# A change to a kernel

A Trainium2 kernel in Tile for eight cores. Each change is traced through the code before it is run; then its result is given, and at the end why.

## The inputs

From the reference program:

~~~python
D_MODEL = 2048
BATCH = 1
SEQ = 512
DEPTH = 1
D_MIX = D_MODEL
M_WIDTH = D_MIX // 2
M_HEADS = 4
M_HEAD_V = M_WIDTH // M_HEADS
M_HEAD_QK = M_HEAD_V // 2
M_CONV = 4
M_CHUNK = 64
S5_CH = D_MIX - M_WIDTH
S5_GROUP_CH = 16
S5_GROUPS = S5_CH // S5_GROUP_CH
S5_STATE = 64
D_FF = 5504
F_CONV = 3
EPS = 1e-6
C_XM = M_WIDTH
C_V = M_WIDTH
C_O = M_WIDTH
C_I = M_HEADS
C_F = M_HEADS
C_U = S5_CH
IN_COLS = C_XM + C_V + C_O + C_I + C_F + C_U
SPLITS = (C_XM, C_XM + C_V, C_XM + C_V + C_O, C_XM + C_V + C_O + C_I, C_XM + C_V + C_O + C_I + C_F)
kernel_name = "hybrid_mlstm_s5_convffn"
f32 = jnp.float32
_first_inputs = setup_float32
_narrow_inputs = setup_float32
~~~

The reference program's inputs, by name, type and shape, before any split over the cores:

~~~text
x: bfloat16 [1, 512, 2048]
norm_mix_g: bfloat16 [1, 2048]
w_in: bfloat16 [1, 2048, 4104]
m_conv_w: bfloat16 [1, 4, 1024]
m_conv_b: bfloat16 [1, 1024]
w_q: bfloat16 [1, 4, 256, 128]
w_k: bfloat16 [1, 4, 256, 128]
m_i_bias: bfloat16 [1, 4]
m_f_bias: bfloat16 [1, 4]
m_head_g: bfloat16 [1, 1024]
m_skip: bfloat16 [1, 1024]
s5_a_re: bfloat16 [1, 64, 64]
s5_a_im: bfloat16 [1, 64, 64]
s5_log_dt: bfloat16 [1, 64]
s5_b_re: bfloat16 [1, 64, 64, 16]
s5_b_im: bfloat16 [1, 64, 64, 16]
s5_c_re: bfloat16 [1, 64, 16, 64]
s5_c_im: bfloat16 [1, 64, 16, 64]
s5_d: bfloat16 [1, 1024]
s5_w_glu: bfloat16 [1, 1024, 1024]
s5_b_glu: bfloat16 [1, 1024]
w_out: bfloat16 [1, 2048, 2048]
norm_ffn_g: bfloat16 [1, 2048]
w_gate: bfloat16 [1, 2048, 5504]
w_val: bfloat16 [1, 2048, 5504]
f_conv_w: bfloat16 [1, 3, 5504]
f_conv_b: bfloat16 [1, 5504]
w_down: bfloat16 [1, 5504, 2048]
norm_final_g: bfloat16 [2048]
~~~

## The kernel

This version passes the check below. Parts that the changes do not touch are left out, as marked.

~~~python
import math
import concourse.bass as bass
from concourse import mybir
G8 = [list(range(8))]
AF = mybir.ActivationFunctionType
OP = mybir.AluOpType
BF = mybir.dt.bfloat16
F32 = mybir.dt.float32
I32 = mybir.dt.int32
EIGHT = ("core_a", "core_b", "hbm")
HEAD = ("core_a", "core_b")
NH = 2
TH = 256
KC = 8
NCH = TH // KC
FJ = 5
FR = 48
NP = 9 + 65 + 1
def input_shard_spec():
    return {
        "w_q": (None, HEAD, None, None),
        "w_k": (None, HEAD, None, None),
        "m_i_bias": (None, HEAD),
        "m_f_bias": (None, HEAD),
        "m_head_g": (None, EIGHT),
        "m_skip": (None, EIGHT),
# ... lines 27 to 45 left out
def kernel(tc, ins, outs):
    nc = tc.nc
    out = outs[0]
    V, S, PL, PE, SY = nc.vector, nc.scalar, nc.gpsimd, nc.tensor, nc.sync
    pid = SY.partition_id()
    own = pid
    oth = nc.s_assert_within(
        pid + 1 - 2 * (pid % 2), 0, 7,
        skip_runtime_bounds_check_because="it is the index with its low bit flipped",
    )
    head = V.partition_id() // 2
    from contextlib import ExitStack
    es = ExitStack()
    with es:
# ... lines 60 to 63 left out
        pM = es.enter_context(tc.psum_pool(name="pM", bufs=4))
        pT = es.enter_context(tc.psum_pool(name="pT", bufs=1))
        def T(shape, dt, name, tag=None):
            return cp.tile(shape, dt, name=name, tag=tag or name)
        def W(shape, dt, name, bufs=1):
            return wk.tile(shape, dt, name=name, bufs=bufs)
        def L(shape, dt, name, bufs=2):
            return late[0].tile(shape, dt, name=name, bufs=bufs)
        def accum(name="A"):
            return pA.tile([128, 512], F32, name="A")
        def mix(name="M"):
            return pM.tile([128, 512], F32, name="M")
        def tps(dt=BF):
            return pT.tile([128, 1024 if dt == BF else 512], dt, name="Tp")
        def bc(ap, shape):
            return ap.to_broadcast(shape)
        def gather(dst, src, stream, pat="R p f -> S p R f"):
            with tc.collective(replica_groups=G8, shared_outs=[dst], sems=1, stream=stream) as cc:
                (r,) = cc.sems
                inc = cc.remote_dma_broadcast_einops(dst, src, remote_sem=r, repeat=pat)
                cc.wait_inc(r, inc, acquire=[dst])
        are = T([128, 4], BF, "are")
        aim = T([128, 4], BF, "aim")
        ldt = T([128, 4], BF, "ldt")
        SY.dma_start(out=are[:], in_=ins["s5_a_re"][0].rearrange("(q g) p -> (g p) q", g=2))
        SY.dma_start(out=aim[:], in_=ins["s5_a_im"][0].rearrange("(q g) p -> (g p) q", g=2))
        dview = ins["s5_log_dt"][0].rearrange("(q g) -> g q", g=2)
        for g in range(2):
            SY.dma_start(out=ldt[g * 64:g * 64 + 64, :], in_=dview[g:g + 1, :].partition_broadcast(64))
        xt2 = [T([128, 2, 2048], BF, f"xtok{t}") for t in range(2)]
        xt_tok = [xt2[t // 2][:, t % 2] for t in range(4)]
        xv = ins["x"][0].rearrange("(t p) d -> t p d", p=128)
        SY.dma_start(out=xt_tok[0], in_=xv[0])
        SY.dma_start(out=xt_tok[1], in_=xv[1])
        bre = T([128, 4, 16], BF, "bre")
        bim = T([128, 4, 16], BF, "bim")
        SY.dma_start(out=bre[:], in_=ins["s5_b_re"][0].rearrange("(q g) p c -> (g p) q c", g=2))
        SY.dma_start(out=bim[:], in_=ins["s5_b_im"][0].rearrange("(q g) p c -> (g p) q c", g=2))
        cre = T([128, 64], BF, "cre")
        cim = T([128, 64], BF, "cim")
        SY.dma_start(out=cre[:], in_=ins["s5_c_re"][0].rearrange("g c p -> (g c) p"))
        SY.dma_start(out=cim[:], in_=ins["s5_c_im"][0].rearrange("g c p -> (g c) p"))
        NR = 56
        prm = T([NR, 128], BF, "prm")
        PL.memset(prm[:], 0.0)
        SY.dma_start(out=prm[0:16, :], in_=ins["norm_mix_g"][0].rearrange("(k p) -> k p", p=128))
        SY.dma_start(out=prm[16:18, :], in_=ins["norm_ffn_g"][0].rearrange("(k p) -> k p", p=128))
        SY.dma_start(out=prm[18:22, :], in_=ins["m_conv_w"][0][:, bass.ds(own * 128, 128)])
        SY.dma_start(out=prm[22:26, :], in_=ins["m_conv_w"][0][:, bass.ds(oth * 128, 128)])
        SY.dma_start(out=prm[26:27, :], in_=ins["m_conv_b"][:, bass.ds(own * 128, 128)])
        SY.dma_start(out=prm[27:28, :], in_=ins["m_conv_b"][:, bass.ds(oth * 128, 128)])
        SY.dma_start(out=prm[28:29, :], in_=ins["m_head_g"][:, :])
        SY.dma_start(out=prm[29:30, :], in_=ins["m_skip"][:, :])
        SY.dma_start(out=prm[30:31, :], in_=ins["s5_d"][:, :])
        SY.dma_start(out=prm[31:32, :], in_=ins["s5_b_glu"][:, :])
        for t in range(3):
            SY.dma_start(out=prm[32 + t * 5:37 + t * 5, :], in_=ins["f_conv_w"][0, t, 0:640].rearrange("(j p) -> j p", p=128))
        SY.dma_start(out=prm[47:50, 0:FR], in_=ins["f_conv_w"][0][:, 640:688])
        SY.dma_start(out=prm[50:55, :], in_=ins["f_conv_b"][0, 0:640].rearrange("(j p) -> j p", p=128))
        SY.dma_start(out=prm[55:56, 0:FR], in_=ins["f_conv_b"][:, 640:688])
        ifb = T([128, 2], BF, "ifb")
        SY.dma_start(out=ifb[:, 0:1], in_=ins["m_i_bias"][:, :].partition_broadcast(128))
        SY.dma_start(out=ifb[:, 1:2], in_=ins["m_f_bias"][:, :].partition_broadcast(128))
        gfr = T([128, 256], BF, "gfr")
        wiv = ins["w_in"][0].rearrange("(k p) f -> p k f", p=128)
        wux = T([128, 3, 16, 128], BF, "wux")
        wu = wux[:, 0]
        wxm = [wux[:, 1], wux[:, 2]]
        SY.dma_start(out=wu, in_=wiv[:, :, bass.ds(own * 128 + 3080, 128)])
        SY.dma_start(out=wxm[0], in_=wiv[:, :, bass.ds(own * 128, 128)])
        SY.dma_start(out=wxm[1], in_=wiv[:, :, bass.ds(oth * 128, 128)])
        wv = T([128, 16, 264], BF, "wv")
        SY.dma_start(out=wv[:, :, 0:128], in_=wiv[:, :, bass.ds(own * 128 + 1024, 128)])
        SY.dma_start(out=wv[:, :, 128:256], in_=wiv[:, :, bass.ds(oth * 128 + 1024, 128)])
        SY.dma_start(out=wv[:, :, 256:264], in_=wiv[:, :, 3072:3080])
        wqk = T([128, 2, 2, 128], BF, "wqk")
        for i, nm in enumerate(("w_q", "w_k")):
            for b, r in enumerate((own, oth)):
                SY.dma_start(out=wqk[:, i, b, :], in_=ins[nm][0, 0][bass.ds((r % 2) * 128, 128), :])
        wo = T([128, 16, 128], BF, "wo")
        SY.dma_start(out=wo[:], in_=wiv[:, :, bass.ds(own * 128 + 2048, 128)])
        SY.dma_start(out=xt_tok[2], in_=xv[2])
        SY.dma_start(out=xt_tok[3], in_=xv[3])
        wglu = T([128, 8, 128], BF, "wglu")
        SY.dma_start(out=wglu[:], in_=ins["s5_w_glu"][0].rearrange("(k p) f -> p k f", p=128))
        xown = T([128, 4, 256], BF, "xown")
        SY.dma_start(out=xown[:], in_=ins["x"][0].rearrange("(t p) d -> p t d", p=128)[:, :, bass.ds(own * 256, 256)])
        wout = T([128, 16, 256], BF, "wout")
        SY.dma_start(out=wout[:], in_=ins["w_out"][0].rearrange("(k p) f -> p k f", p=128))
        gv = ins["w_gate"][0].rearrange("(k p) f -> p k f", p=128)
# ... lines 154 to 161 left out
        def load_ffn_a():
            SY.dma_start(out=wga[0][:], in_=gv[:, :, 0:256])
            SY.dma_start(out=wla[0][:], in_=lv[:, :, 0:256])
        def load_ffn_b():
            wga[1] = T([128, 16, 384], BF, "wgb", "wux")
            wla[1] = T([128, 16, 384], BF, "wlb", "wv")
            SY.dma_start(out=wga[1][:], in_=gv[:, :, 256:640])
            SY.dma_start(out=wla[1][:], in_=lv[:, :, 256:640])
            SY.dma_start(out=wgr[:, :, 0:48], in_=gv[:, :, 640:688])
            SY.dma_start(out=wgr[:, :, 64:112], in_=lv[:, :, 640:688])
        def load_down():
            for r0, n, tag in ((0, 3, "xtok0"), (3, 3, "xtok1"), (6, 2, "CA")):
                w = T([128, n, FJ, 256], BF, f"wd{r0}", tag)
                for i in range(n):
                    wd[r0 + i] = w[:, i]
                    SY.dma_start(out=w[:, i], in_=dv[r0 + i, 0:640].rearrange("(j p) f -> p j f", p=128))
            wdr[0] = T([FR, 8, 256], BF, "wdr", "wo")
            SY.dma_start(out=wdr[0][:], in_=dv[:, 640:688].rearrange("r p f -> p r f"))
            SY.dma_start(out=gfr[:], in_=ins["norm_final_g"].rearrange("(o f) -> o f", o=1).partition_broadcast(128))
        idf = T([128, 128], F32, "idf")
        PL.memset(idf[:], 1.0)
        PL.affine_select(idf[:], idf[:], pattern=[[-1, 128]], compare_op=OP.is_equal, fill=0.0, base=0, channel_multiplier=1)
        idb = T([128, 128], BF, "idb")
# ... lines 185 to 188 left out
        onf = T([128, 128], F32, "onf")
# ... lines 190 to 196 left out
        mhalf = T([128, 4], F32, "mhalf")
# ... lines 198 to 200 left out
        pp = tps()
        PE.transpose(pp[:, 0:NR], prm[:], idb[0:NR, 0:NR])
        pc = T([128, NR], F32, "pc")
        V.tensor_copy(pc[:], pp[:, 0:NR])
        def col(i):
            return pc[:, i:i + 1]
        stat = T([128, 4, 2], F32, "stat")
        rst = T([128, 4], F32, "rst")
        xT = [T([128, 16, TH], BF, f"xT{h}") for h in range(NH)]
        def norm_x(h):
            for t in (2 * h, 2 * h + 1):
                xx = xt_tok[t]
                j1 = W([128, 1024], BF, "junk1")
                j2 = W([128, 1024], BF, "junk2")
                S.activation(j1[:], xx[:, 0:1024], AF.Square, accum_out=stat[:, t, 0:1])
                V.scalar_tensor_tensor(j2[:], xx[:, 1024:2048], 1.0, xx[:, 1024:2048], op0=OP.mult, op1=OP.mult, accum_out=stat[:, t, 1:2])
                ms = W([128, 1], F32, "ms")
                V.tensor_tensor(ms[:], stat[:, t, 0:1], stat[:, t, 1:2], op=OP.add)
                V.tensor_scalar(ms[:], ms[:], 1.0 / 2048, 1e-6, op0=OP.mult, op1=OP.add)
                PL.tensor_tensor(rst[:, t:t + 1], ms[:], mhalf[:, 0:1], op=OP.pow)
                V.tensor_scalar(xx, xx, rst[:, t:t + 1], None, op0=OP.mult)
            for kk in range(4):
                p = tps()
                pv = p.rearrange("p (k t) -> p k t", k=4)
                for k in range(4):
                    for t in range(2):
                        PE.transpose(pv[:, k, t * 128:t * 128 + 128], xt_tok[2 * h + t][:, (kk * 4 + k) * 128:(kk * 4 + k + 1) * 128], idb[:])
                for k in range(4):
                    d = kk * 4 + k
                    if k % 2:
                        S.activation(xT[h][:, d, :], pv[:, k, :], AF.Identity, scale=col(d))
                    else:
                        V.tensor_scalar(xT[h][:, d, :], pv[:, k, :], col(d), None, op0=OP.mult)
        Kt = T([128, KC, 128], BF, "Kt")
        ET = T([128, KC, 2, 128], BF, "ET")
        CA = T([128, KC, 2, 4, 32], BF, "CA")
        rho0 = T([128, 2, 4, NCH + 1], F32, "rho0")
        trig = T([128, 2, 4, NP], F32, "trig")
        sctx = ExitStack()
        def s5_setup():
            st = sctx.enter_context(tc.sbuf_pool(name="st", bufs=1))
            def X(shape, dt, name):
                return st.tile(shape, dt, name=name)
# ... lines 244 to 250 left out
            MG = 12582912.0
# ... lines 252 to 261 left out
            prod = X([128, 2, 4, NP], F32, "prod")
            V.tensor_tensor(prod[:, 1], bc(xt[:].unsqueeze(2), [128, 4, NP]), bc(mf[:].unsqueeze(1), [128, 4, NP]), op=OP.mult)
            V.tensor_scalar(prod[:, 0], prod[:, 1], 0.25, None, op0=OP.add)
            rnd = X([128, 2, 4, NP], F32, "rnd")
            V.tensor_scalar(rnd[:], prod[:], MG, None, op0=OP.add)
            V.tensor_scalar(rnd[:], rnd[:], -MG, None, op0=OP.add)
            V.tensor_tensor(prod[:], prod[:], rnd[:], op=OP.subtract)
# ... lines 269 to 282 left out
            P = X([128, 2, 4, 9], F32, "P")
# ... lines 284 to 307 left out
            F = X([128, 2, 4, 8], F32, "F")
# ... lines 309 to 318 left out
            E = X([128, KC, 2, 4, 2, 16], BF, "E")
            PL.memset(E[:], 0.0)
            def fj(r):
                return bc(F[:, r].rearrange("p q j -> p j q").unsqueeze(3), [128, KC, 4, 16])
            def bb(b):
                return bc(b[:].unsqueeze(1), [128, KC, 4, 16])
            for eng, ri, (b1, b2), op in ((V, 0, (bre, bim), OP.subtract), (PL, 1, (bim, bre), OP.add)):
# ... lines 326 to 329 left out
                for g in range(2):
                    sl = slice(64 * g, 64 * g + 64)
                    eng.tensor_tensor(E[sl, :, ri, :, g, :], e1[sl], e2[sl], op=op)
            for hh in range(2):
                p = tps()
                pv = p.rearrange("p (j r s) -> p j r s", j=4, r=2)
                for j in range(4):
                    for ri in range(2):
                        PE.transpose(pv[:, j, ri, :], E[:, hh * 4 + j, ri].rearrange("p q g c -> p (q g c)"), idb[:])
                S.copy(ET[:, hh * 4:hh * 4 + 4], pv)
            pi = X([128, 1], I32, "pi")
            PL.iota(pi[:], pattern=[[0, 1]], base=0, channel_multiplier=1)
            V.tensor_scalar(pi[:], pi[:], 4, 1, op0=OP.arith_shift_right, op1=OP.bitwise_and)
            mk = X([128, 2], F32, "mk")
            V.tensor_copy(mk[:, 1:2], pi[:])
            V.tensor_scalar(mk[:, 0:1], mk[:, 1:2], -1.0, 1.0, op0=OP.mult, op1=OP.add)
            Cm = X([128, 2, 2, 64], BF, "Cm")
            for ri, c in enumerate((cre, cim)):
                for g in range(2):
                    V.tensor_scalar(Cm[:, ri, g, :], c[:], mk[:, g:g + 1], None, op0=OP.mult)
            p = tps()
            for ri in range(2):
                PE.transpose(p[:, ri * 128:ri * 128 + 128], Cm[:, ri].rearrange("p g s -> p (g s)"), idb[:])
            CT = X([128, 2, 4, 32], BF, "CT")
            S.copy(CT[:].rearrange("p r q c -> p (r q c)"), p[:, 0:256])
            CTn = X([128, 4, 32], BF, "CTn")
            S.mul(CTn[:], CT[:, 1], -1.0)
            def pw(r):
                return bc(P[:, r, :, 1:9].rearrange("p q t -> p t q").unsqueeze(3), [128, KC, 4, 32])
            def cc_(c):
                return bc(c.unsqueeze(1), [128, KC, 4, 32])
            for eng, ri, (x1, x2) in ((V, 0, (CT[:, 0], CTn[:])), (PL, 1, (CTn[:], CT[:, 0]))):
                c1 = T([128, KC, 4, 32], F32, f"c1{ri}", f"hx{2 * ri}")
                c2 = T([128, KC, 4, 32], F32, f"c2{ri}", f"hx{2 * ri + 1}")
                eng.tensor_tensor(c1[:], pw(0), cc_(x1), op=OP.mult)
                eng.tensor_tensor(c2[:], pw(1), cc_(x2), op=OP.mult)
                eng.tensor_tensor(CA[:, :, ri], c1[:], c2[:], op=OP.add if ri == 0 else OP.subtract)
            PL.memset(Kt[:], 0.0)
            pk = mix()
            for j in range(KC):
                for ri in range(2):
                    for q in range(4):
                        PE.matmul(
                            pk[32 * q:32 * q + 32, j * 32:j * 32 + 32],
                            E[:, j, ri, q].rearrange("p g c -> p (g c)"),
                            CT[:, 0, q, :] if ri == 0 else CTn[:, q, :],
# ... lines 376 to 380 left out
        uP = [T([128, KC, NCH], BF, f"uP{h}") for h in range(NH)]
        xms = T([128, 2, 3 + 512], BF, "xms")
        V.memset(xms[:, :, 0:3], 0.0)
        vv = [T([128, 2, 2, 128], BF, f"vv{h}") for h in range(NH)]
        gts = [T([128, 2, 2, 4], F32, f"gts{h}") for h in range(NH)]
        tho = [T([128, TH], BF, f"tho{h}") for h in range(NH)]
        def proj_u(h):
            p = accum()
            for k in range(16):
                PE.matmul(p[:, 0:TH], wu[:, k, :], xT[h][:, k, :], start=(k == 0), stop=(k == 15))
            S.copy(uP[h][:], p[:, 0:TH].rearrange("p (k s) -> p s k", s=KC))
        def proj_xm(h):
            p = accum()
            for i in range(2):
                for k in range(16):
                    PE.matmul(p[:, i * TH:i * TH + TH], wxm[i][:, k, :], xT[h][:, k, :], start=(k == 0), stop=(k == 15))
            S.copy(xms[:, :, 3 + TH * h:3 + TH * h + TH], p[:].rearrange("p (i t) -> p i t", i=2))
        def proj_v(h):
            for t in range(2):
                p = accum()
                for k in range(16):
                    PE.matmul(p[:, 0:264], xT[h][:, k, t * 128:t * 128 + 128], wv[:, k, :], start=(k == 0), stop=(k == 15))
                S.copy(vv[h][:, t].rearrange("p a b -> p (a b)"), p[:, 0:256])
                S.copy(gts[h][:, t].rearrange("p a b -> p (a b)"), p[:, 256:264])
        def proj_o(h):
            p = accum()
            for k in range(16):
                PE.matmul(p[:, 0:TH], wo[:, k, :], xT[h][:, k, :], start=(k == 0), stop=(k == 15))
            S.activation(tho[h][:], p[:, 0:TH], AF.Tanh, scale=0.5)
# ... lines 410 to 412 left out
        yG, mG, sG = [None] * 2, [None] * 2, [None] * 2
# ... lines 414 to 458 left out
        def glu(h):
            if h == 0:
                V.tensor_scalar(hb[:], col(31), 0.5, None, op0=OP.mult)
            p = accum()
            for r in range(8):
                PE.matmul(p[:, 0:TH], wglu[:, r, :], yG[h][:, r, :], start=(r == 0), stop=(r == 7))
            tg = W([128, TH], F32, "tg")
            S.activation(tg[:], p[:, 0:TH], AF.Tanh, scale=0.5, bias=hb[:])
            yh = W([128, TH], F32, "yh")
            V.tensor_scalar(yh[:], yg[h][:], 0.5, None, op0=OP.mult)
            sm = T([128, TH], BF, f"sm{h}")
            V.scalar_tensor_tensor(sm[:].rearrange("p (k s) -> p s k", s=KC), tg[:].rearrange("p (s k) -> p s k", s=KC), 1.0,
                                   yh[:].rearrange("p (s k) -> p s k", s=KC), op0=OP.add, op1=OP.mult)
            sG[h] = T([128, 8, TH], BF, f"sG{h}", "sG")
            gather(sG[h][:], sm[:], "s")
        dgw = T([128, 2, 4, 128], BF, "dgw")
        hcb = T([128, 2], F32, "hcb")
        gsc = T([128, 2], F32, "gsc")
        ifs = T([128, 2], F32, "ifs")
        def mlstm_setup():
            for i in range(2):
                for t in range(4):
                    V.tensor_scalar(dgw[:, i, t, :], idb[:], col(18 + 4 * i + t), None, op0=OP.mult)
            V.tensor_scalar(hcb[:], pc[:, 26:28], 0.5, None, op0=OP.mult)
            V.tensor_scalar(gsc[:], pc[:, 28:30], 0.5, None, op0=OP.mult)
            V.tensor_copy(ifs[:], ifb[:])
        cc2 = [T([128, 2, TH], BF, f"cc{h}") for h in range(NH)]
# ... lines 486 to 490 left out
        LS = math.log(128.0 ** -0.5)
        def mlstm_conv(h):
            p = mix()
            for i in range(2):
                for t in range(4):
                    PE.matmul(p[:, i * TH:i * TH + TH], dgw[:, i, t, :], xms[:, i, h * TH + t:h * TH + t + TH], start=(t == 0), stop=(t == 3))
            th = W([128, 2, TH], F32, "cth")
            sx = W([128, 2, TH], F32, "csx")
            for i in range(2):
                S.activation(th[:, i], p[:, i * TH:i * TH + TH], AF.Tanh, scale=0.5, bias=hcb[:, i:i + 1])
                V.tensor_scalar(sx[:, i], p[:, i * TH:i * TH + TH], col(26 + i), 0.5, op0=OP.add, op1=OP.mult)
            V.scalar_tensor_tensor(cc2[h][:], th[:], 1.0, sx[:], op0=OP.add, op1=OP.mult)
            p = mix()
            for i in range(2):
                for b in range(2):
                    PE.matmul(p[:, i * TH:i * TH + TH], wqk[:, i, b, :], cc2[h][:, b, :], start=(b == 0), stop=(b == 1))
            S.copy(qk[h][:].rearrange("p a b -> p (a b)"), p[:])
        def mlstm_gates(h):
            gi = W([128, 2, 2], F32, "gi")
            V.tensor_tensor(gi[:], gts[h][:, :, :, bass.ds(head, 1)].squeeze(3), bc(ifs[:].unsqueeze(1), [128, 2, 2]), op=OP.add)
            ii, ff = gi[:, :, 0], gi[:, :, 1]
            af = W([128, 2], F32, "af")
            V.scalar_tensor_tensor(af[:], ff, -1.0, ff, op0=OP.mult, op1=OP.max)
            tf = W([128, 2], F32, "tf")
            S.activation(tf[:], af[:], AF.Tanh, scale=0.5)
            S.activation(tf[:], tf[:], AF.Ln, scale=0.5, bias=half[:])
            V.scalar_tensor_tensor(lf[h][:], ff, 0.0, tf[:], op0=OP.min, op1=OP.add)
            p = mix()
            prev = [lf[g][:, t:t + 1] for g in range(h + 1) for t in range(2)]
            for t in range(2):
                n = 2 * h + t
                PE.matmul(p[:, t:t + 1], triu[:], lf[h][:, t:t + 1], start=True, stop=(n == 0))
                for m in range(n):
                    PE.matmul(p[:, t:t + 1], onf[:], prev[m], start=False, stop=(m == n - 1))
            bs = W([128, 2], F32, "bs")
            V.tensor_copy(bs[:], p[:, 0:2])
            V.tensor_tensor(av[h][:], ii, bs[:], op=OP.subtract)
            V.tensor_scalar(ab[h][:], av[h][:], LS, None, op0=OP.add)
            p = mix()
            for n, src in enumerate((av[h], bs)):
                for t in range(2):
                    dg = W([128, 128], F32, f"dg{n}{t}")
                    V.tensor_scalar(dg[:], idf[:], src[:, t:t + 1], None, op0=OP.mult)
                    PE.matmul(p[:, n * TH + t * 128:n * TH + t * 128 + 128], onf[:], dg[:], start=True, stop=True)
            init = 0.0 if h == 0 else Am[h - 1][:, TH - 1:TH]
            V.tensor_tensor_scan(Am[h][:], zer[:], p[:, 0:TH], init, op0=OP.max, op1=OP.max)
            Em = W([128, TH], F32, "Em")
            V.tensor_tensor(Em[:], p[:, TH:2 * TH], Am[h][:], op=OP.add)
            S.activation(Em[:], Em[:], AF.Exp, scale=-1.0)
            return Em
        def mlstm_attn(h, Em):
# ... lines 542 to 544 left out
            for jt in range(njt):
# ... lines 546 to 553 left out
                st_ = wk.tile([128, TH], BF, name="sT", bufs=4)
# ... lines 555 to 561 left out
            D = W([128, TH], F32, "D")
# ... lines 563 to 582 left out
            V.tensor_scalar(skc[:], cc2[h][:, 0, :], gsc[:, 1:2], None, op0=OP.mult)
            t1 = W([128, TH], F32, "mt1")
            V.tensor_tensor(t1[:], pn[:, 0:TH], rr[:], op=OP.mult)
# ... lines 586 to 590 left out
        xres = T([128, 2, 512], BF, "xres")
        xrg = T([128, 2, 512], BF, "xrg")
        x1 = [None] * 2
# ... lines 594 to 597 left out
        def resid_setup():
            p = tps()
            pv = p.rearrange("p (c t) -> p c t", c=2)
            for t in range(4):
                for c in range(2):
                    PE.transpose(pv[:, c, t * 128:t * 128 + 128], xown[:, t, c * 128:c * 128 + 128], idb[:])
            S.copy(xres[:], pv)
            for c in range(2):
                V.tensor_scalar(xrg[:, c, :], xres[:, c, :], col(16 + c), None, op0=OP.mult)
        def outp(h):
            p = accum()
            for c in range(2):
                for k in range(16):
                    src = mG[h] if k < 8 else sG[h]
                    PE.matmul(p[:, c * TH:c * TH + TH], wout[:, k, c * 128:c * 128 + 128], src[:, k % 8, :], start=(k == 0), stop=(k == 15))
            xm_ = T([128, 2, TH], BF, f"xmsg{h}")
            for c in range(2):
                V.scalar_tensor_tensor(xm_[:, c], p[:, c * TH:c * TH + TH], col(16 + c), xrg[:, c, h * TH:h * TH + TH], op0=OP.mult, op1=OP.add)
            xG[h] = T([128, 8, 2, TH], BF, f"xG{h}", f"xT{h}")
            gather(xG[h][:].rearrange("p r c t -> p r (c t)"), xm_[:].rearrange("p c t -> p (c t)"), "x")
            x1[h] = L([128, 2, TH], F32, "x1", 1)
            V.tensor_tensor(x1[h][:], p[:].rearrange("p (c t) -> p c t", c=2), xres[:, :, h * TH:h * TH + TH], op=OP.add)
            sq = W([128, 2, TH], BF, "xsq")
            S.activation(sq[:], x1[h][:], AF.Square)
            ps = mix()
            for t in range(2):
                for c in range(2):
                    PE.matmul(ps[:, t:t + 1], sq[:, c, t * 128:t * 128 + 128], onb[:, 0:1], start=(c == 0), stop=(c == 1))
            ss = T([128, 2], F32, f"ss{h}")
            V.tensor_copy(ss[:], ps[:, 0:2])
            gather(stG[h][:], ss[:], "t")
            sm = W([128, 2], F32, "ssum")
            V.tensor_reduce(sm[:], stG[h][:].rearrange("p r t -> p t r"), axis=mybir.AxisListType.X, op=OP.add)
            V.tensor_scalar(sm[:], sm[:], 1.0 / 2048, 1e-6, op0=OP.mult, op1=OP.add)
            PL.tensor_tensor(sm[:], sm[:], mhalf[:, 0:2], op=OP.pow)
            pr = mix()
            for t in range(2):
                dg = W([128, 128], F32, f"dr{t}")
                V.tensor_scalar(dg[:], idf[:], sm[:, t:t + 1], None, op0=OP.mult)
                PE.matmul(pr[:, t * 128:t * 128 + 128], onf[:], dg[:], start=True, stop=True)
            S.copy(rsF[h][:], pr[:, 0:TH])
        def resid_back(h):
            for t in range(2):
                p = mix()
                for c in range(2):
                    PE.transpose(p[:, c * 128:c * 128 + 128], x1[h][:, c, t * 128:t * 128 + 128], idf[:])
                x1k[2 * h + t] = T([128, 256], F32, f"x1k{2 * h + t}", ("cc0", "cc1", "qk0", "qk1")[2 * h + t])
                S.copy(x1k[2 * h + t][:], p[:, 0:256])
        glb = [None] * (FJ + 1)
        hG = [[None] * (FJ + 1) for h in range(NH)]
        HTAG = (("hx0", "hx1", "hx2", "hx3", "ET", "yG"), ("mG", "hx0", "hx1", "hx2", "hx3", "ET"))
        GTAG = ("zs0", "zs1", "zin", "rho0", "Am0", "Am1")
        def ffn(h, j):
            p = accum()
            P = 128 if j < FJ else FR
# ... lines 653 to 663 left out
            else:
# ... lines 665 to 669 left out
                wi = [pc[0:FR, 47 + t:48 + t] for t in range(3)]
                bi = pc[0:FR, 55:56]
# ... lines 672 to 709 left out
        norm_x(0)
        s5_setup()
        sctx.close()
        late[0] = es.enter_context(tc.sbuf_pool(name="lt", bufs=1, reuse_waits="tile"))
        mlstm_setup()
        proj_u(0)
# ... lines 716 to 719 left out
        s5(0)
        proj_o(0)
        norm_x(1)
# ... lines 723 to 752 left out
~~~

## The check

Each version is built for the chip and then run in the instruction-level simulator with its race detector on. The run must end, and the outputs must be finite and agree with the reference within bounds. A version can fail by a data race, a semaphore race, a deadlock, NaN or inf, wrong values, a read of memory that it has not written, or a refusal by the build. The simulator fills memory that was never written with NaN and refuses most reads of bytes that still belong to an earlier tile. Tile gives a tile its slot at its first write; tiles of one tag take their slots in the order in which the code first writes them, while other ready work may be reordered; a deadlock over slots is found when the kernel is built.

## Change 1, to the kernel above

~~~diff
--- before.py
+++ after.py
@@ -20,6 +20,8 @@
     return {
         "w_q": (None, HEAD, None, None),
         "w_k": (None, HEAD, None, None),
+        "m_conv_w": (None, None, HEAD),
+        "m_conv_b": (None, HEAD),
         "m_i_bias": (None, HEAD),
         "m_f_bias": (None, HEAD),
         "m_head_g": (None, EIGHT),
@@ -47,13 +49,9 @@
     nc = tc.nc
     out = outs[0]
     V, S, PL, PE, SY = nc.vector, nc.scalar, nc.gpsimd, nc.tensor, nc.sync
-    pid = SY.partition_id()
-    own = pid
-    oth = nc.s_assert_within(
-        pid + 1 - 2 * (pid % 2), 0, 7,
-        skip_runtime_bounds_check_because="it is the index with its low bit flipped",
-    )
-    head = V.partition_id() // 2
+    vpid = V.partition_id()
+    head = vpid // 2
+    par = vpid % 2
     from contextlib import ExitStack
     es = ExitStack()
     with es:
@@ -85,71 +83,73 @@
         are = T([128, 4], BF, "are")
         aim = T([128, 4], BF, "aim")
         ldt = T([128, 4], BF, "ldt")
-        SY.dma_start(out=are[:], in_=ins["s5_a_re"][0].rearrange("(q g) p -> (g p) q", g=2))
-        SY.dma_start(out=aim[:], in_=ins["s5_a_im"][0].rearrange("(q g) p -> (g p) q", g=2))
         dview = ins["s5_log_dt"][0].rearrange("(q g) -> g q", g=2)
-        for g in range(2):
-            SY.dma_start(out=ldt[g * 64:g * 64 + 64, :], in_=dview[g:g + 1, :].partition_broadcast(64))
         xt2 = [T([128, 2, 2048], BF, f"xtok{t}") for t in range(2)]
         xt_tok = [xt2[t // 2][:, t % 2] for t in range(4)]
         xv = ins["x"][0].rearrange("(t p) d -> t p d", p=128)
+        S.dma_start(out=are[:], in_=ins["s5_a_re"][0].rearrange("(q g) p -> (g p) q", g=2))
+        S.dma_start(out=aim[:], in_=ins["s5_a_im"][0].rearrange("(q g) p -> (g p) q", g=2))
+        for g in range(2):
+            S.dma_start(out=ldt[g * 64:g * 64 + 64, :], in_=dview[g:g + 1, :].partition_broadcast(64))
         SY.dma_start(out=xt_tok[0], in_=xv[0])
         SY.dma_start(out=xt_tok[1], in_=xv[1])
+        NR = 56
+        NA = 26
+        prma = T([NA, 128], BF, "prma")
+        prmb = T([NR - NA, 128], BF, "prmb")
         bre = T([128, 4, 16], BF, "bre")
         bim = T([128, 4, 16], BF, "bim")
-        SY.dma_start(out=bre[:], in_=ins["s5_b_re"][0].rearrange("(q g) p c -> (g p) q c", g=2))
-        SY.dma_start(out=bim[:], in_=ins["s5_b_im"][0].rearrange("(q g) p c -> (g p) q c", g=2))
         cre = T([128, 64], BF, "cre")
         cim = T([128, 64], BF, "cim")
-        SY.dma_start(out=cre[:], in_=ins["s5_c_re"][0].rearrange("g c p -> (g c) p"))
-        SY.dma_start(out=cim[:], in_=ins["s5_c_im"][0].rearrange("g c p -> (g c) p"))
-        NR = 56
-        prm = T([NR, 128], BF, "prm")
-        PL.memset(prm[:], 0.0)
-        SY.dma_start(out=prm[0:16, :], in_=ins["norm_mix_g"][0].rearrange("(k p) -> k p", p=128))
-        SY.dma_start(out=prm[16:18, :], in_=ins["norm_ffn_g"][0].rearrange("(k p) -> k p", p=128))
-        SY.dma_start(out=prm[18:22, :], in_=ins["m_conv_w"][0][:, bass.ds(own * 128, 128)])
-        SY.dma_start(out=prm[22:26, :], in_=ins["m_conv_w"][0][:, bass.ds(oth * 128, 128)])
-        SY.dma_start(out=prm[26:27, :], in_=ins["m_conv_b"][:, bass.ds(own * 128, 128)])
-        SY.dma_start(out=prm[27:28, :], in_=ins["m_conv_b"][:, bass.ds(oth * 128, 128)])
-        SY.dma_start(out=prm[28:29, :], in_=ins["m_head_g"][:, :])
-        SY.dma_start(out=prm[29:30, :], in_=ins["m_skip"][:, :])
-        SY.dma_start(out=prm[30:31, :], in_=ins["s5_d"][:, :])
-        SY.dma_start(out=prm[31:32, :], in_=ins["s5_b_glu"][:, :])
-        for t in range(3):
-            SY.dma_start(out=prm[32 + t * 5:37 + t * 5, :], in_=ins["f_conv_w"][0, t, 0:640].rearrange("(j p) -> j p", p=128))
-        SY.dma_start(out=prm[47:50, 0:FR], in_=ins["f_conv_w"][0][:, 640:688])
-        SY.dma_start(out=prm[50:55, :], in_=ins["f_conv_b"][0, 0:640].rearrange("(j p) -> j p", p=128))
-        SY.dma_start(out=prm[55:56, 0:FR], in_=ins["f_conv_b"][:, 640:688])
+        pid = SY.partition_id()
+        own = pid
+        hd2 = pid // 2
+        S.dma_start(out=prma[0:16, :], in_=ins["norm_mix_g"][0].rearrange("(k p) -> k p", p=128))
+        S.dma_start(out=bre[:], in_=ins["s5_b_re"][0].rearrange("(q g) p c -> (g p) q c", g=2))
+        S.dma_start(out=bim[:], in_=ins["s5_b_im"][0].rearrange("(q g) p c -> (g p) q c", g=2))
+        S.dma_start(out=cre[:], in_=ins["s5_c_re"][0].rearrange("g c p -> (g c) p"))
+        S.dma_start(out=cim[:], in_=ins["s5_c_im"][0].rearrange("g c p -> (g c) p"))
+        wiv = ins["w_in"][0].rearrange("(k p) f -> p k f", p=128)
+        wux = T([128, 16, 384], BF, "wux")
+        wu = wux[:].rearrange("p k f -> p (k f)")[:, 0:2048].rearrange("p (k f) -> p k f", k=16)
+        wxm = wux[:].rearrange("p k f -> p (k f)")[:, 2048:6144].rearrange("p (k f) -> p k f", k=16)
+        SY.dma_start(out=wu, in_=wiv[:, :, bass.ds(own * 128 + 3080, 128)])
+        S.dma_start(out=prma[16:24, :].rearrange("(t i) p -> t i p", t=4), in_=ins["m_conv_w"][0].rearrange("t (i p) -> t i p", i=2))
+        SY.dma_start(out=wxm, in_=wiv[:, :, bass.ds(hd2 * 256, 256)])
+        S.dma_start(out=prma[24:26, :], in_=ins["m_conv_b"][0].rearrange("(i p) -> i p", i=2))
+        wv = T([128, 16, 264], BF, "wv")
+        SY.dma_start(out=wv[:, :, 0:256], in_=wiv[:, :, bass.ds(hd2 * 256 + 1024, 256)])
+        SY.dma_start(out=wv[:, :, 256:264], in_=wiv[:, :, 3072:3080])
         ifb = T([128, 2], BF, "ifb")
         SY.dma_start(out=ifb[:, 0:1], in_=ins["m_i_bias"][:, :].partition_broadcast(128))
         SY.dma_start(out=ifb[:, 1:2], in_=ins["m_f_bias"][:, :].partition_broadcast(128))
-        gfr = T([128, 256], BF, "gfr")
-        wiv = ins["w_in"][0].rearrange("(k p) f -> p k f", p=128)
-        wux = T([128, 3, 16, 128], BF, "wux")
-        wu = wux[:, 0]
-        wxm = [wux[:, 1], wux[:, 2]]
-        SY.dma_start(out=wu, in_=wiv[:, :, bass.ds(own * 128 + 3080, 128)])
-        SY.dma_start(out=wxm[0], in_=wiv[:, :, bass.ds(own * 128, 128)])
-        SY.dma_start(out=wxm[1], in_=wiv[:, :, bass.ds(oth * 128, 128)])
-        wv = T([128, 16, 264], BF, "wv")
-        SY.dma_start(out=wv[:, :, 0:128], in_=wiv[:, :, bass.ds(own * 128 + 1024, 128)])
-        SY.dma_start(out=wv[:, :, 128:256], in_=wiv[:, :, bass.ds(oth * 128 + 1024, 128)])
-        SY.dma_start(out=wv[:, :, 256:264], in_=wiv[:, :, 3072:3080])
+        SY.dma_start(out=xt_tok[2], in_=xv[2])
+        SY.dma_start(out=xt_tok[3], in_=xv[3])
         wqk = T([128, 2, 2, 128], BF, "wqk")
         for i, nm in enumerate(("w_q", "w_k")):
-            for b, r in enumerate((own, oth)):
-                SY.dma_start(out=wqk[:, i, b, :], in_=ins[nm][0, 0][bass.ds((r % 2) * 128, 128), :])
+            SY.dma_start(out=wqk[:, i], in_=ins[nm][0, 0].rearrange("(b p) f -> p b f", b=2))
+        PL.memset(prmb[:], 0.0)
+        def prm(r0, n, src, w=128):
+            SY.dma_start(out=prmb[r0 - NA:r0 - NA + n, 0:w], in_=src)
+        prm(30, 1, ins["s5_d"][:, :])
         wo = T([128, 16, 128], BF, "wo")
         SY.dma_start(out=wo[:], in_=wiv[:, :, bass.ds(own * 128 + 2048, 128)])
-        SY.dma_start(out=xt_tok[2], in_=xv[2])
-        SY.dma_start(out=xt_tok[3], in_=xv[3])
+        prm(28, 1, ins["m_head_g"][:, :])
+        prm(29, 1, ins["m_skip"][:, :])
+        prm(31, 1, ins["s5_b_glu"][:, :])
+        prm(26, 2, ins["norm_ffn_g"][0].rearrange("(k p) -> k p", p=128))
         wglu = T([128, 8, 128], BF, "wglu")
         SY.dma_start(out=wglu[:], in_=ins["s5_w_glu"][0].rearrange("(k p) f -> p k f", p=128))
+        for t in range(3):
+            prm(32 + t * 5, 5, ins["f_conv_w"][0, t, 0:640].rearrange("(j p) -> j p", p=128))
+        prm(47, 3, ins["f_conv_w"][0][:, 640:688], FR)
+        prm(50, 5, ins["f_conv_b"][0, 0:640].rearrange("(j p) -> j p", p=128))
+        prm(55, 1, ins["f_conv_b"][:, 640:688], FR)
         xown = T([128, 4, 256], BF, "xown")
         SY.dma_start(out=xown[:], in_=ins["x"][0].rearrange("(t p) d -> p t d", p=128)[:, :, bass.ds(own * 256, 256)])
         wout = T([128, 16, 256], BF, "wout")
         SY.dma_start(out=wout[:], in_=ins["w_out"][0].rearrange("(k p) f -> p k f", p=128))
+        gfr = T([128, 256], BF, "gfr")
         gv = ins["w_gate"][0].rearrange("(k p) f -> p k f", p=128)
         lv = ins["w_val"][0].rearrange("(k p) f -> p k f", p=128)
         dv = ins["w_down"][0].rearrange("(r x) f -> r x f", r=8)
@@ -198,32 +198,30 @@
         V.memset(mhalf[:], -0.5)
         half = T([128, 1], F32, "half")
         V.memset(half[:], 0.5)
-        pp = tps()
-        PE.transpose(pp[:, 0:NR], prm[:], idb[0:NR, 0:NR])
-        pc = T([128, NR], F32, "pc")
-        V.tensor_copy(pc[:], pp[:, 0:NR])
-        def col(i):
-            return pc[:, i:i + 1]
+        pca = T([128, NA], F32, "pca")
+        pcb = T([128, NR - NA], F32, "pcb")
+        def param_a():
+            pp = tps()
+            PE.transpose(pp[:, 0:NA], prma[:], idb[0:NA, 0:NA])
+            V.tensor_copy(pca[:], pp[:, 0:NA])
+        def param_b():
+            pp = tps()
+            PE.transpose(pp[:, 0:NR - NA], prmb[:], idb[0:NR - NA, 0:NR - NA])
+            V.tensor_copy(pcb[:], pp[:, 0:NR - NA])
+        def cols(i, n, P=128):
+            return pca[0:P, i:i + n] if i < NA else pcb[0:P, i - NA:i - NA + n]
+        def col(i, P=128):
+            return cols(i, 1, P)
         stat = T([128, 4, 2], F32, "stat")
         rst = T([128, 4], F32, "rst")
         xT = [T([128, 16, TH], BF, f"xT{h}") for h in range(NH)]
+        rsr = [T([128, TH], F32, f"rsr{h}") for h in range(NH)]
         def norm_x(h):
-            for t in (2 * h, 2 * h + 1):
-                xx = xt_tok[t]
-                j1 = W([128, 1024], BF, "junk1")
-                j2 = W([128, 1024], BF, "junk2")
-                S.activation(j1[:], xx[:, 0:1024], AF.Square, accum_out=stat[:, t, 0:1])
-                V.scalar_tensor_tensor(j2[:], xx[:, 1024:2048], 1.0, xx[:, 1024:2048], op0=OP.mult, op1=OP.mult, accum_out=stat[:, t, 1:2])
-                ms = W([128, 1], F32, "ms")
-                V.tensor_tensor(ms[:], stat[:, t, 0:1], stat[:, t, 1:2], op=OP.add)
-                V.tensor_scalar(ms[:], ms[:], 1.0 / 2048, 1e-6, op0=OP.mult, op1=OP.add)
-                PL.tensor_tensor(rst[:, t:t + 1], ms[:], mhalf[:, 0:1], op=OP.pow)
-                V.tensor_scalar(xx, xx, rst[:, t:t + 1], None, op0=OP.mult)
             for kk in range(4):
-                p = tps()
+                p = pM.tile([128, 1024], BF, name="M")
                 pv = p.rearrange("p (k t) -> p k t", k=4)
-                for k in range(4):
-                    for t in range(2):
+                for t in range(2):
+                    for k in range(4):
                         PE.transpose(pv[:, k, t * 128:t * 128 + 128], xt_tok[2 * h + t][:, (kk * 4 + k) * 128:(kk * 4 + k + 1) * 128], idb[:])
                 for k in range(4):
                     d = kk * 4 + k
@@ -231,14 +229,36 @@
                         S.activation(xT[h][:, d, :], pv[:, k, :], AF.Identity, scale=col(d))
                     else:
                         V.tensor_scalar(xT[h][:, d, :], pv[:, k, :], col(d), None, op0=OP.mult)
+        def stat_x(h):
+            pr = mix()
+            for t in (2 * h, 2 * h + 1):
+                xx = xt_tok[t]
+                jj = T([128, 2, 1024], BF, f"junk{t}", "yG")
+                j1, j2 = jj[:, 0], jj[:, 1]
+                S.activation(j1, xx[:, 0:1024], AF.Square, accum_out=stat[:, t, 0:1])
+                V.scalar_tensor_tensor(j2, xx[:, 1024:2048], 1.0, xx[:, 1024:2048], op0=OP.mult, op1=OP.mult, accum_out=stat[:, t, 1:2])
+                ms = W([128, 1], F32, "ms")
+                V.tensor_tensor(ms[:], stat[:, t, 0:1], stat[:, t, 1:2], op=OP.add)
+                V.tensor_scalar(ms[:], ms[:], 1.0 / 2048, 1e-6, op0=OP.mult, op1=OP.add)
+                PL.tensor_tensor(rst[:, t:t + 1], ms[:], mhalf[:, 0:1], op=OP.pow)
+                dg = W([128, 128], F32, f"dx{t % 2}")
+                V.tensor_scalar(dg[:], idf[:], rst[:, t:t + 1], None, op0=OP.mult)
+                PE.matmul(pr[:, (t % 2) * 128:(t % 2) * 128 + 128], onf[:], dg[:], start=True, stop=True)
+            S.copy(rsr[h][:], pr[:, 0:TH])
         Kt = T([128, KC, 128], BF, "Kt")
         ET = T([128, KC, 2, 128], BF, "ET")
         CA = T([128, KC, 2, 4, 32], BF, "CA")
         rho0 = T([128, 2, 4, NCH + 1], F32, "rho0")
         trig = T([128, 2, 4, NP], F32, "trig")
         sctx = ExitStack()
+        st = sctx.enter_context(tc.sbuf_pool(name="st", bufs=1))
+        Es = [st.tile([128, KC, 2, 4, 2, 16], BF, name="E")]
+        PL.memset(Es[0][:], 0.0)
+        PL.memset(Kt[:], 0.0)
+        CT = st.tile([128, 2, 4, 2, 16], BF, name="CT")
+        PL.memset(CT[:], 0.0)
+        PL.memset(CA[:], 0.0)
         def s5_setup():
-            st = sctx.enter_context(tc.sbuf_pool(name="st", bufs=1))
             def X(shape, dt, name):
                 return st.tile(shape, dt, name=name)
             dt_ = X([128, 4], F32, "dt_")
@@ -259,10 +279,10 @@
             mf = X([128, NP], F32, "mf")
             V.memset(mf[:, 74:75], 0.5)
             V.tensor_copy(mf[:, 0:74], mi[:, 0:74])
-            prod = X([128, 2, 4, NP], F32, "prod")
+            prod = T([128, 2, 4, NP], F32, "prod", "mG")
             V.tensor_tensor(prod[:, 1], bc(xt[:].unsqueeze(2), [128, 4, NP]), bc(mf[:].unsqueeze(1), [128, 4, NP]), op=OP.mult)
             V.tensor_scalar(prod[:, 0], prod[:, 1], 0.25, None, op0=OP.add)
-            rnd = X([128, 2, 4, NP], F32, "rnd")
+            rnd = T([128, 2, 4, NP], F32, "rnd", "sG")
             V.tensor_scalar(rnd[:], prod[:], MG, None, op0=OP.add)
             V.tensor_scalar(rnd[:], rnd[:], -MG, None, op0=OP.add)
             V.tensor_tensor(prod[:], prod[:], rnd[:], op=OP.subtract)
@@ -316,8 +336,7 @@
             V.tensor_tensor(f1[:], P[:, 0, :, 0:8], ci, op=OP.mult)
             V.tensor_tensor(f2[:], P[:, 1, :, 0:8], cr, op=OP.mult)
             V.tensor_tensor(F[:, 1], f1[:], f2[:], op=OP.add)
-            E = X([128, KC, 2, 4, 2, 16], BF, "E")
-            PL.memset(E[:], 0.0)
+            E = Es[0]
             def fj(r):
                 return bc(F[:, r].rearrange("p q j -> p j q").unsqueeze(3), [128, KC, 4, 16])
             def bb(b):
@@ -329,42 +348,45 @@
                 eng.tensor_tensor(e2[:], fj(1), bb(b2), op=OP.mult)
                 for g in range(2):
                     sl = slice(64 * g, 64 * g + 64)
-                    eng.tensor_tensor(E[sl, :, ri, :, g, :], e1[sl], e2[sl], op=op)
+                    (V if g else eng).tensor_tensor(E[sl, :, ri, :, g, :], e1[sl], e2[sl], op=op)
             for hh in range(2):
                 p = tps()
                 pv = p.rearrange("p (j r s) -> p j r s", j=4, r=2)
                 for j in range(4):
                     for ri in range(2):
                         PE.transpose(pv[:, j, ri, :], E[:, hh * 4 + j, ri].rearrange("p q g c -> p (q g c)"), idb[:])
-                S.copy(ET[:, hh * 4:hh * 4 + 4], pv)
-            pi = X([128, 1], I32, "pi")
-            PL.iota(pi[:], pattern=[[0, 1]], base=0, channel_multiplier=1)
-            V.tensor_scalar(pi[:], pi[:], 4, 1, op0=OP.arith_shift_right, op1=OP.bitwise_and)
-            mk = X([128, 2], F32, "mk")
-            V.tensor_copy(mk[:, 1:2], pi[:])
-            V.tensor_scalar(mk[:, 0:1], mk[:, 1:2], -1.0, 1.0, op0=OP.mult, op1=OP.add)
+                (V.tensor_copy if hh else S.copy)(ET[:, hh * 4:hh * 4 + 4], pv)
             Cm = X([128, 2, 2, 64], BF, "Cm")
             for ri, c in enumerate((cre, cim)):
-                for g in range(2):
-                    V.tensor_scalar(Cm[:, ri, g, :], c[:], mk[:, g:g + 1], None, op0=OP.mult)
+                S.copy(Cm[:, ri], bc(c[:].unsqueeze(1), [128, 2, 64]))
             p = tps()
             for ri in range(2):
                 PE.transpose(p[:, ri * 128:ri * 128 + 128], Cm[:, ri].rearrange("p g s -> p (g s)"), idb[:])
-            CT = X([128, 2, 4, 32], BF, "CT")
-            S.copy(CT[:].rearrange("p r q c -> p (r q c)"), p[:, 0:256])
-            CTn = X([128, 4, 32], BF, "CTn")
+            pcv = p[:, 0:256].rearrange("p (r q g c) -> p r q g c", r=2, q=4, g=2)
+            CTc = X([128, 3, 4, 16], BF, "CTc")
+            for g in range(2):
+                sl = slice(64 * g, 64 * g + 64)
+                V.tensor_copy(CTc[sl, 0:2], pcv[sl, :, :, g, :])
+                S.copy(CT[sl, :, :, g, :], CTc[sl, 0:2])
+            V.tensor_scalar(CTc[:, 2], CTc[:, 1], -1.0, None, op0=OP.mult)
+            CTn = X([128, 4, 2, 16], BF, "CTn")
             S.mul(CTn[:], CT[:, 1], -1.0)
             def pw(r):
-                return bc(P[:, r, :, 1:9].rearrange("p q t -> p t q").unsqueeze(3), [128, KC, 4, 32])
-            def cc_(c):
-                return bc(c.unsqueeze(1), [128, KC, 4, 32])
-            for eng, ri, (x1, x2) in ((V, 0, (CT[:, 0], CTn[:])), (PL, 1, (CTn[:], CT[:, 0]))):
-                c1 = T([128, KC, 4, 32], F32, f"c1{ri}", f"hx{2 * ri}")
-                c2 = T([128, KC, 4, 32], F32, f"c2{ri}", f"hx{2 * ri + 1}")
+                return bc(P[:, r, :, 1:9].rearrange("p q t -> p t q").unsqueeze(3), [128, KC, 4, 16])
+            def cc_(r):
+                return bc(CTc[:, r].unsqueeze(1), [128, KC, 4, 16])
+            CA5 = CA[:].rearrange("p t r q (g c) -> p t r q g c", g=2)
+            for eng, ri, (x1, x2) in ((V, 0, (0, 1)), (PL, 1, (2, 0))):
+                c1 = T([128, KC, 4, 16], F32, f"c1{ri}", f"hx{2 * ri}")
+                c2 = T([128, KC, 4, 16], F32, f"c2{ri}", f"hx{2 * ri + 1}")
                 eng.tensor_tensor(c1[:], pw(0), cc_(x1), op=OP.mult)
                 eng.tensor_tensor(c2[:], pw(1), cc_(x2), op=OP.mult)
-                eng.tensor_tensor(CA[:, :, ri], c1[:], c2[:], op=OP.add if ri == 0 else OP.subtract)
-            PL.memset(Kt[:], 0.0)
+                for g in range(2):
+                    sl = slice(64 * g, 64 * g + 64)
+                    if ri == 0:
+                        V.tensor_tensor(CA5[sl, :, 0, :, g, :], c1[sl], c2[sl], op=OP.subtract)
+                    else:
+                        (V if g else PL).tensor_tensor(CA5[sl, :, 1, :, g, :], c1[sl], c2[sl], op=OP.subtract)
             pk = mix()
             for j in range(KC):
                 for ri in range(2):
@@ -372,7 +394,7 @@
                         PE.matmul(
                             pk[32 * q:32 * q + 32, j * 32:j * 32 + 32],
                             E[:, j, ri, q].rearrange("p g c -> p (g c)"),
-                            CT[:, 0, q, :] if ri == 0 else CTn[:, q, :],
+                            CT[:, 0, q].rearrange("p g c -> p (g c)") if ri == 0 else CTn[:, q].rearrange("p g c -> p (g c)"),
                             start=(ri == 0), stop=(ri == 1), tile_position=(0, 32 * q),
                         )
             for q in range(4):
@@ -388,25 +410,28 @@
             p = accum()
             for k in range(16):
                 PE.matmul(p[:, 0:TH], wu[:, k, :], xT[h][:, k, :], start=(k == 0), stop=(k == 15))
-            S.copy(uP[h][:], p[:, 0:TH].rearrange("p (k s) -> p s k", s=KC))
+            V.tensor_tensor(uP[h][:], p[:, 0:TH].rearrange("p (k s) -> p s k", s=KC), rsr[h][:].rearrange("p (k s) -> p s k", s=KC), op=OP.mult)
         def proj_xm(h):
             p = accum()
             for i in range(2):
                 for k in range(16):
-                    PE.matmul(p[:, i * TH:i * TH + TH], wxm[i][:, k, :], xT[h][:, k, :], start=(k == 0), stop=(k == 15))
-            S.copy(xms[:, :, 3 + TH * h:3 + TH * h + TH], p[:].rearrange("p (i t) -> p i t", i=2))
+                    PE.matmul(p[:, i * TH:i * TH + TH], wxm[:, k, i * 128:i * 128 + 128], xT[h][:, k, :], start=(k == 0), stop=(k == 15))
+            V.tensor_tensor(xms[:, :, 3 + TH * h:3 + TH * h + TH], p[:].rearrange("p (i t) -> p i t", i=2), bc(rsr[h][:].unsqueeze(1), [128, 2, TH]), op=OP.mult)
         def proj_v(h):
             for t in range(2):
                 p = accum()
                 for k in range(16):
                     PE.matmul(p[:, 0:264], xT[h][:, k, t * 128:t * 128 + 128], wv[:, k, :], start=(k == 0), stop=(k == 15))
-                S.copy(vv[h][:, t].rearrange("p a b -> p (a b)"), p[:, 0:256])
-                S.copy(gts[h][:, t].rearrange("p a b -> p (a b)"), p[:, 256:264])
+                r = rst[:, 2 * h + t:2 * h + t + 1]
+                S.mul(gts[h][:, t].rearrange("p a b -> p (a b)"), p[:, 256:264], r)
+                S.mul(vv[h][:, t].rearrange("p a b -> p (a b)"), p[:, 0:256], r)
         def proj_o(h):
             p = accum()
             for k in range(16):
                 PE.matmul(p[:, 0:TH], wo[:, k, :], xT[h][:, k, :], start=(k == 0), stop=(k == 15))
-            S.activation(tho[h][:], p[:, 0:TH], AF.Tanh, scale=0.5)
+            to = W([128, TH], F32, "to")
+            V.tensor_tensor(to[:], p[:, 0:TH], rsr[h][:], op=OP.mult)
+            S.activation(tho[h][:], to[:], AF.Tanh, scale=0.5)
         zin = T([128, 2, 4, NCH + 1], F32, "zin")
         zs = [T([128, 2, 4, NCH + 1], F32, f"zs{h}") for h in range(NH)]
         yg = [T([128, TH], BF, f"yg{h}") for h in range(NH)]
@@ -478,9 +503,8 @@
         def mlstm_setup():
             for i in range(2):
                 for t in range(4):
-                    V.tensor_scalar(dgw[:, i, t, :], idb[:], col(18 + 4 * i + t), None, op0=OP.mult)
-            V.tensor_scalar(hcb[:], pc[:, 26:28], 0.5, None, op0=OP.mult)
-            V.tensor_scalar(gsc[:], pc[:, 28:30], 0.5, None, op0=OP.mult)
+                    V.tensor_scalar(dgw[:, i, t, :], idb[:], col(16 + 2 * t + i), None, op0=OP.mult)
+            V.tensor_scalar(hcb[:], cols(24, 2), 0.5, None, op0=OP.mult)
             V.tensor_copy(ifs[:], ifb[:])
         cc2 = [T([128, 2, TH], BF, f"cc{h}") for h in range(NH)]
         qk = [T([128, 2, TH], BF, f"qk{h}") for h in range(NH)]
@@ -498,7 +522,7 @@
             sx = W([128, 2, TH], F32, "csx")
             for i in range(2):
                 S.activation(th[:, i], p[:, i * TH:i * TH + TH], AF.Tanh, scale=0.5, bias=hcb[:, i:i + 1])
-                V.tensor_scalar(sx[:, i], p[:, i * TH:i * TH + TH], col(26 + i), 0.5, op0=OP.add, op1=OP.mult)
+                S.activation(sx[:, i], p[:, i * TH:i * TH + TH], AF.Identity, scale=0.5, bias=hcb[:, i:i + 1])
             V.scalar_tensor_tensor(cc2[h][:], th[:], 1.0, sx[:], op0=OP.add, op1=OP.mult)
             p = mix()
             for i in range(2):
@@ -580,9 +604,9 @@
             rr = W([128, TH], F32, "rrep")
             S.copy(rr[:], pr[:, 0:TH])
             skc = W([128, TH], F32, "skc")
-            V.tensor_scalar(skc[:], cc2[h][:, 0, :], gsc[:, 1:2], None, op0=OP.mult)
+            V.tensor_scalar(skc[:], cc2[h][:].rearrange("p a b -> p (a b)")[:, bass.ds(par * TH, TH)], gsc[:, 1:2], None, op0=OP.mult)
             t1 = W([128, TH], F32, "mt1")
-            V.tensor_tensor(t1[:], pn[:, 0:TH], rr[:], op=OP.mult)
+            V.tensor_tensor(t1[:], pn[:, bass.ds(par * TH, TH)], rr[:], op=OP.mult)
             V.scalar_tensor_tensor(t1[:], t1[:], gsc[:, 0:1], skc[:], op0=OP.mult, op1=OP.add)
             mm = T([128, TH], BF, f"mm{h}")
             V.scalar_tensor_tensor(mm[:], tho[h][:], 1.0, t1[:], op0=OP.add, op1=OP.mult)
@@ -603,7 +627,7 @@
                     PE.transpose(pv[:, c, t * 128:t * 128 + 128], xown[:, t, c * 128:c * 128 + 128], idb[:])
             S.copy(xres[:], pv)
             for c in range(2):
-                V.tensor_scalar(xrg[:, c, :], xres[:, c, :], col(16 + c), None, op0=OP.mult)
+                V.tensor_scalar(xrg[:, c, :], xres[:, c, :], col(26 + c), None, op0=OP.mult)
         def outp(h):
             p = accum()
             for c in range(2):
@@ -612,7 +636,7 @@
                     PE.matmul(p[:, c * TH:c * TH + TH], wout[:, k, c * 128:c * 128 + 128], src[:, k % 8, :], start=(k == 0), stop=(k == 15))
             xm_ = T([128, 2, TH], BF, f"xmsg{h}")
             for c in range(2):
-                V.scalar_tensor_tensor(xm_[:, c], p[:, c * TH:c * TH + TH], col(16 + c), xrg[:, c, h * TH:h * TH + TH], op0=OP.mult, op1=OP.add)
+                V.scalar_tensor_tensor(xm_[:, c], p[:, c * TH:c * TH + TH], col(26 + c), xrg[:, c, h * TH:h * TH + TH], op0=OP.mult, op1=OP.add)
             xG[h] = T([128, 8, 2, TH], BF, f"xG{h}", f"xT{h}")
             gather(xG[h][:].rearrange("p r c t -> p r (c t)"), xm_[:].rearrange("p c t -> p (c t)"), "x")
             x1[h] = L([128, 2, TH], F32, "x1", 1)
@@ -667,8 +691,8 @@
                 vs = L([FR, TH], F32, "vs")
                 S.copy(vs[:], p[64:112, 0:TH])
                 pg, pl = p[0:FR, 0:TH], vs[:]
-                wi = [pc[0:FR, 47 + t:48 + t] for t in range(3)]
-                bi = pc[0:FR, 55:56]
+                wi = [col(47 + t, FR) for t in range(3)]
+                bi = col(55, FR)
             g = glb[j]
             o = h * TH
             V.tensor_tensor(g[0:P, 2 + o:2 + o + TH], pg, rsF[h][0:P, :], op=OP.mult)
@@ -707,7 +731,9 @@
             ot = T([128, 8, 256], BF, f"ot{t}", "xT0")
             V.tensor_scalar(ot[:], oG[:, :, 0:128].bitcast(BF), sm[:], None, op0=OP.mult)
             SY.dma_start(out=out[0, t * 128:t * 128 + 128, :], in_=ot[:].rearrange("p r f -> p (r f)"))
+        param_a()
         norm_x(0)
+        stat_x(0)
         s5_setup()
         sctx.close()
         late[0] = es.enter_context(tc.sbuf_pool(name="lt", bufs=1, reuse_waits="tile"))
@@ -717,9 +743,12 @@
         mlstm_conv(0)
         proj_v(0)
         E0 = mlstm_gates(0)
+        norm_x(1)
+        stat_x(1)
+        param_b()
+        V.tensor_scalar(gsc[:], cols(28, 2), 0.5, None, op0=OP.mult)
         s5(0)
         proj_o(0)
-        norm_x(1)
         mlstm_attn(0, E0)
         proj_u(1)
         glu(0)
~~~

### Trace

1. Hunks in order, without judgement.
   - Spec: `m_conv_w` and `m_conv_b` become HEAD-sharded.
   - Indices: `oth` goes, and `par` and `hd2` come.
   - Loads: some move to the scalar queue; `prm` splits into `prma` (26 rows) and `prmb` (30); `wux` is re-laid; `wv` and `wqk` take natural order.
   - Parameters: `pca`, `pcb`, `cols`.
   - Norm: `norm_x` no longer scales tokens; `stat_x` makes `rst` and `rsr`; junk moves to tag `yG`.
   - S5: `E`, `CT`, `CA`, `Kt` are cleared early; `prod` and `rnd` use tags `mG` and `sG`; `CTc` replaces the mask.
   - Projections multiply by `rsr` or `rst`.
   - Convolution columns, `hcb`, `gsc`, the `par` slices, residual columns and `ffn` names change.
   - Call order: `param_a`, `stat_x`, an earlier `norm_x(1)`, and `param_b`.

2. Do the shards match? A head has 1024/4 = 256 channels, so `m_conv_w` becomes [1,4,256] and `m_conv_b` [1,256]. Row 16+2t+i of `prma` holds tap t, half i. The convolution uses `col(16 + 2 * t + i)`: t=0,i=0 gives 16; t=2,i=1 gives 21; t=3,i=1 gives 23. Bias rows are 24 and 25, read by `cols(24, 2)`. The numbers agree. The rest of `input_shard_spec` is left out.

3. Is the destination `prma[16:24, :].rearrange("(t i) p -> t i p", t=4)` legal? Its dims are [2 rows,4], [1 row,2], [1,128]. The Trainium skill's DMA page warns that a non-leading SBUF dim stepping whole partitions builds but is mis-addressed. Read literally, rows 17, 19, 21 and 23 would not be filled. However, step 2 rows equals count 2 times step 1 row, so the two dims describe one run of eight rows, and the source is likewise 1024 contiguous elements: t steps 256, i steps 128. If the builder folds them, the operand is the legal [1 row,8],[1,128]. The printed code does not show whether it folds. This remains the main risk, unlike the page's `(k p) f -> p k f`, whose partition dims cannot fold in their order.

4. Is each parameter column written before use? `prma` rows 0–15, 16–23 and 24–25 cover 26 without a memset, subject to step 3. `param_a()` precedes `norm_x(0)`, which reads 0–15. `prmb` is memset, then rows 26–55 are loaded; the 48-wide rows leave zeros. `param_b()` precedes `s5(0)` and `glu(0)`. `gsc` is written immediately after from 28 and 29, before `mlstm_attn(0, E0)`. Column 31 is `pcb` index 5, column 47 index 21, column 55 index 29 of 30. `ffn` is partly left out.

5. Weight layout: `wux` holds 16·384 = 6144 elements. `wu` takes 0–2047 and `wxm` 2048–6143, which is 16·256. Half i is `wxm[:, k, i*128:i*128+128]`. On core 5, `hd2` is 2, so `wxm` starts at 512 and v at 1536, ending at 1792. `wqk` takes rows b·128+p. Conv outputs, q/k contractions and v all use natural halves, so contraction order agrees. The own half on core 5 is `par=1`, columns 256–511 of `cc2` and `pn`; on core 4 it is 0–255. `pn`'s producer is left out, but the former code already used its first 256 columns for the own half with value halves laid by `vv`. VectorE may read PSUM; there is one PSUM input and one SBUF input, as the Trainium skill's PSUM page requires.

6. Does delayed normalization preserve values? `xT` is x times gain. RMS scaling depends only on the token, so it commutes with the projection. `stat_x` builds diagonals for t=0,1, then t=2,3; ones times diagonal puts each token's `rst` in its column on all partitions. `proj_u` permutes both p and `rsr` by `p (k s) -> p s k`. `proj_xm` broadcasts over i. `proj_o` multiplies before Tanh. `proj_v` has tokens on partitions and uses `rst[:, 2h+t]`: columns 0,1 then 2,3. `S.mul` takes a per-partition multiplier, a form ScalarE scale supports. All four projections are covered.

7. Could slot reuse block? Junk is 2·1024·2 = 4096 bytes, the same as an 8·256 bf16 gather buffer. The `yG` order is junk0, junk1, junk2, junk3, then the s5 buffer; no junk is read later, so each releases after its two writes. `prod` and `rnd` are 2·4·75·4 = 2400 bytes and are consumed inside `s5_setup`, before their gathers. Could a peer write early into `sG`? `shared_outs=[dst]` declares the destination to the collective, as is also done for `xG`, which reuses `xT` slots. Tile tracks that reuse.

8. PSUM: the bf16 [128,1024] tile is 2048 bytes, one bank, the size of the fp32 `M` tile. Four slots rotate; `pr` is first written after its diagonal. `norm_x` and `stat_x` hold no tile past their copies, so moving them before `s5(0)` forms no wait cycle. PSUM readers and TensorE share tracked tiles.

9. S5: after transposition, partitions 64g–64g+63 need only columns of group g. `pcv[sl, :, :, g, :]` selects exactly these; for g=1 both operands start at partition 64. The off-blocks of `CT`, `CA` and `E` come from the Pool memsets before the calls. Real `CA` is P0·C0−P1·C1 and imaginary P0·(−C1)−P1·C0, as before, with indices (0,1) and (2,0). `CTc[:, 2]` is written before either broadcast reads it. The matmul views flatten (g c) to 32. Does GpSimd meet PSUM? Its operands `c1`, `c2` and `CA5` are all SBUF. `s5_setup` is partly left out.

10. Convolution: old sx was (p+b)·0.5; new is 0.5p + `hcb`, with `hcb` = 0.5b. Equal. Residual columns move from 16 to 26, where `norm_ffn_g` now sits. Added `rsr` (2 KiB), `to` (1 KiB) and dx (1 KiB) are balanced by 4 KiB of removed junk, and setup loses 4800 bytes. Growth is small.

11. Weighing: the arithmetic, slots and ordering close. The only open access is the split-partition destination of step 3; if taken unfolded it would leave rows unwritten and show as a read of unwritten memory. Its dims fold exactly into eight successive partitions, so the riskiest access most likely lands properly. The forecast is a pass with that reservation.

Verdict before the run: it passes the check (chance of passing: 72 in 100).

### Result

The version read memory that it had not written, or went out of bounds.

~~~text
concourse.bass_interp.WorkerFailure: Worker process crashed during simulation: 1 (exit code 1), 2 (exit code 1), 3 (exit code 1), 4 (exit code 1), 5 (exit code 1), 6 (exit code 1), 7 (exit code 1), 8 (exit code 1)
Worker 1 raised ValueError: prma_122: access pattern [[256, 4], [1, 256]] at element offset 2048, with 2-byte elements, spans bytes [0, 512) of each partition, counted from the tensor's first byte there, but the tensor's bytes there are [0, 256). On trn2 a run past the end does not wrap into the next partition: it lands on whatever is allocated after the tensor in the same one. Keep the access inside the tensor, or allocate one tensor that covers the whole range
(The other workers' errors are in this exception's `raised`, and on stderr.)
~~~

## Trying a fix

Step 3 names this access. In worker 1's line, offset 2048 is row 16 times 128, and `[[256, 4], [1, 256]]` runs 512 bytes through a 256-byte row of `prma`. A repair must leave rows as the only partition dim; one load per tap does so.

~~~diff
--- before.py
+++ after.py
@@ -115,5 +115,6 @@
         wxm = wux[:].rearrange("p k f -> p (k f)")[:, 2048:6144].rearrange("p (k f) -> p k f", k=16)
         SY.dma_start(out=wu, in_=wiv[:, :, bass.ds(own * 128 + 3080, 128)])
-        S.dma_start(out=prma[16:24, :].rearrange("(t i) p -> t i p", t=4), in_=ins["m_conv_w"][0].rearrange("t (i p) -> t i p", i=2))
+        for t in range(4):
+            S.dma_start(out=prma[16 + 2 * t:18 + 2 * t, :], in_=ins["m_conv_w"][0, t].rearrange("(i p) -> i p", i=2))
         SY.dma_start(out=wxm, in_=wiv[:, :, bass.ds(hd2 * 256, 256)])
         S.dma_start(out=prma[24:26, :], in_=ins["m_conv_b"][0].rearrange("(i p) -> i p", i=2))
~~~

Each destination is now two whole rows, the form that the `m_conv_b` load already has, and tap t, half i still lands in row 16 + 2t + i, which `mlstm_setup` reads. Three more DMAs go to the scalar queue and no space is added. The crash came during the simulation, so later parts, such as the `par` slices and the slots shared with gather buffers, may still hide a second fault. Chance of passing: 80 in 100.

The patched version passed the check.

The run confirms the cause: with two whole rows per destination the check passes; the patched version was not run on a chip. The patch cures the fault and keeps the row map 16 + 2t + i, the HEAD-sharded weights and the scalar queue. It gives up the single load, using four DMAs instead. The `par` slices and shared slots that the forecast doubted raised no error, but no run tested those hunks alone.

## Why change 1 failed

The deciding rule is in the message and in the Trainium skill's DMA page: an SBUF operand takes its partition from dim 0 alone, and later steps stay inside that partition's row. Before the change, `prm[18:22, :]` and `prm[22:26, :]` were plain row ranges, and only the DRAM side was sliced.

The page measures on trn2 that such data lands in unrelated SBUF bytes. The intended i=1 rows would not be filled by this transfer.

The trace in hindsight. Step 3 found the right line and rule, then let it go: "the two dims describe one run of eight rows". It left open a fold of t with i, by flat indexing, and step 11 rested the pass on that fold. The inner pair i, p folds too, since i's step equals p's length, and the message shows that this pair was the one joined. Joining t with i would have given the plain eight rows. With i and p joined, the partition dim names only rows 16, 18, 20 and 22, and each run of 256 elements stays in its row's partition, so step 11's "most likely lands properly" was false. The neighbouring load `prma[24:26, :]` kept the destination plain and reshaped only the DRAM side, which showed the safe form.

Step 11 also expected the fault to show as a read of unwritten memory; the refusal was of the DMA's own access past the end of the row.

Of the deciding steps, the row numbers of step 2 hold: the patched version fills the same rows and passes.

To carry over. When the SBUF side of a DMA is rearranged so that a partition split leaves a non-leading dim stepping whole rows, take the partition from dim 0 alone and compare the remaining run with one row's bytes; do the reshaping on the DRAM side or use separate DMAs. A destination walked through a DGE shape register is exempt.
